# A change to a kernel

A Trainium2 kernel in raw Bass. Each change is traced through the code before it is run; then its result is given, and at the end why.

## The inputs

From the reference program:

~~~python
D_MODEL = 1024
BATCH = 1
SEQ = 1024
DEPTH = 1
DEC_BATCH = 8
DEC_SEQ = 8
PAST_LEN = 1024
PAGE_SIZE = 128
D_CONV = D_MODEL // 2
CONV_WIDTH = 3
N_HEADS = 8
HEAD_DIM = 64
D_ATT = N_HEADS * HEAD_DIM
D_FF = 4 * D_MODEL
Q_BLOCK = 128
RMS_EPS = 1e-6
SB_BIAS_INIT = -8.0
SPLIT_POINTS = (D_CONV, 2 * D_CONV, 3 * D_CONV,
                3 * D_CONV + D_ATT, 3 * D_CONV + 2 * D_ATT, 3 * D_CONV + 3 * D_ATT,
                3 * D_CONV + 3 * D_ATT + D_MODEL)
D_IN = 3 * D_CONV + 3 * D_ATT + 2 * D_MODEL
kernel_name = "hybrid_shortconv_stickbreaking_step"
_drawn_inputs = setup_inputs
def setup_inputs(seed: int = 0) -> dict:
    key = jax.random.key(seed)
    ks = jax.random.split(key, 20)
    n_pages = PAST_LEN // PAGE_SIZE
    n_used = DEC_BATCH * n_pages
    n_pool = n_used + n_used // 4
    f32 = jnp.float32
    x_prompt = jax.random.normal(ks[0], (BATCH, SEQ, D_MODEL), f32)
    x_sample = jax.random.normal(ks[1], (DEC_BATCH, DEC_SEQ, D_MODEL), f32)
    cache_k = jax.random.normal(ks[2], (DEPTH, n_pool, PAGE_SIZE, N_HEADS, HEAD_DIM), f32)
    cache_v = jax.random.normal(ks[3], (DEPTH, n_pool, PAGE_SIZE, N_HEADS, HEAD_DIM), f32)
    state_conv = jax.random.normal(ks[4], (DEPTH, DEC_BATCH, CONV_WIDTH - 1, D_CONV), f32)
    page_table = jax.random.permutation(ks[5], n_pool)[:n_used].astype(jnp.int32).reshape(DEC_BATCH, n_pages)
    norm1_w = 1.0 + 0.02 * jax.random.normal(ks[6], (DEPTH, D_MODEL), f32)
    w_in = jax.random.normal(ks[7], (DEPTH, D_MODEL, D_IN), f32) * D_MODEL ** -0.5
    conv_w = jax.random.normal(ks[8], (DEPTH, CONV_WIDTH, D_CONV), f32) * CONV_WIDTH ** -0.5
    w_proj_conv = jax.random.normal(ks[9], (DEPTH, D_CONV, D_MODEL), f32) * D_CONV ** -0.5
    w_proj_attn = jax.random.normal(ks[10], (DEPTH, D_ATT, D_MODEL), f32) * D_ATT ** -0.5
    att_bias = SB_BIAS_INIT + 0.1 * jax.random.normal(ks[16], (DEPTH, N_HEADS), f32)
    w_out = jax.random.normal(ks[11], (DEPTH, D_MODEL, D_MODEL), f32) * D_MODEL ** -0.5
    norm2_w = 1.0 + 0.02 * jax.random.normal(ks[12], (DEPTH, D_MODEL), f32)
    w_up = jax.random.normal(ks[13], (DEPTH, D_MODEL, D_FF), f32) * D_MODEL ** -0.5
    w_down = jax.random.normal(ks[14], (DEPTH, D_FF, D_MODEL), f32) * D_FF ** -0.5
    norm_f_w = 1.0 + 0.02 * jax.random.normal(ks[15], (D_MODEL,), f32)
    return {"x_prompt": x_prompt, "x_sample": x_sample, "cache_k": cache_k, "cache_v": cache_v,
            "state_conv": state_conv, "page_table": page_table, "norm1_w": norm1_w, "w_in": w_in,
            "conv_w": conv_w, "w_proj_conv": w_proj_conv, "w_proj_attn": w_proj_attn,
            "att_bias": att_bias, "w_out": w_out,
            "norm2_w": norm2_w, "w_up": w_up, "w_down": w_down, "norm_f_w": norm_f_w}
def setup_inputs(seed=0):
    import zlib
    import numpy as np
    out = dict(_drawn_inputs(seed))
    spreads = {}
    factors = {'cache_k': 5.94,
     'cache_v': 4.694,
     'w_proj_attn': 4.687,
     'att_bias': 8.0,
     'norm2_w': 3.39,
     'norm_f_w': 2.846}
    for name, (base, spread) in spreads.items():
        noise = np.random.default_rng([zlib.crc32(name.encode()), seed]).standard_normal(out[name].shape)
        drawn = base * np.exp(spread * noise) if base else spread * noise
        out[name] = __import__('jax').numpy.asarray(drawn.astype(out[name].dtype))
    for name, factor in factors.items():
        out[name] = (out[name] * factor).astype(out[name].dtype)
    return out
~~~

## The kernel

This version passes the check below. Parts that the changes do not touch are left out, as marked.

~~~python
from contextlib import ExitStack
import collections
import itertools
import concourse.bass as bass
from concourse import mybir
F32 = mybir.dt.float32
F32R = mybir.dt.float32r
I32 = mybir.dt.int32
ALU = mybir.AluOpType
ACT = mybir.ActivationFunctionType
P = 128
EPS = 1e-6
Z_MAX = 40.0
MASKED = -1e30
Q, K, V, C, U, B = range(6)
# ... lines 16 to 22 stand in the diff
def hybrid_layer(nc, x_prompt, x_sample, cache_k, cache_v, state_conv, page_table, norm1_w, w_in, conv_w,
                 w_proj_conv, w_proj_attn, att_bias, w_out, norm2_w, w_up, w_down, norm_f_w,
                 y_prompt, y_sample, k_prompt, v_prompt, conv_prompt, k_sample, v_sample, conv_sample):
    _, SEQ, D = x_prompt.shape
    NSEQ, NEW, _ = x_sample.shape
    _, N_POOL, PAGE, NH, HD = cache_k.shape
    N_PAGES = page_table.shape[1]
    DC = state_conv.shape[3]
    D_FF = w_up.shape[2]
    SMP = NSEQ * NEW
    NTOK = SEQ + SMP
    KT = D // P
    NB = SEQ // P
    NPAIR = NH * HD // P
    PAST = N_PAGES * PAGE
# ... lines 38 to 43 stand in the diff
    COL_GC, COL_GA = 3 * DC + 3 * NH * HD, 3 * DC + 3 * NH * HD + D
    xp = x_prompt.rearrange("o (a p) n -> p (o a) n", p=P)
# ... lines 46 to 48 left out
    ck = cache_k.rearrange("o n p h d -> (o n) p (h d)")
    cv = cache_v.rearrange("o n p h d -> (o n) p (h d)")
# ... lines 51 to 59 left out
    with ctx:
        cursor = [(nc.sbuf_base + 31) // 32 * 32]
        def place(name, shape, dt, at=None):
            size = 4
            for n in shape[1:]:
                size *= n
            off = cursor[0] if at is None else at
            if at is None:
                cursor[0] += (size + 31) // 32 * 32
# ... lines 69 to 78 stand in the diff
        AT_W2 = AT_CW + 3 * NPAIR
        N_COL = AT_W2 + KT
# ... lines 81 to 83 left out
        pages = place("pages", [1, NSEQ * N_PAGES], I32)
# ... lines 85 to 89 left out
        WIDE = KT * NTOK
# ... lines 91 to 100 left out
        br = place("br", [P, WIDE], F32)
# ... lines 102 to 133 left out
        qs = place("qs", [P, NPAIR * SMP], F32)
        ks = place("ks", [P, NPAIR * SMP], F32)
        vs = place("vs", [SMP, NPAIR * P], F32)
# ... lines 137 to 144 left out
        tl = [place(f"tl{s}", [P, GRAN * 2 * P], F32R) for s in range(NT)]
        stage = [place(f"stage{s}", [P, GRAN * P], F32) for s in range(2)]
        otmp = place("otmp", [P, 2 * P], F32)
        ends = place("ends", [P, NPAIR * N_END], F32)
        zc = [place(f"zc{s}", [P, SEQ], F32) for s in range(NZ)]
        assert cursor[0] <= r4
        kx.append(place("kx1", [P, NTOK], F32R))
        qz = [place(f"qz{h}", [P, SEQ], F32R) for h in range(2)]
# ... lines 153 to 160 stand in the diff
        swT = place("swT", [P, (N_PAGES + 1) * P], F32)
        end_rows = place("end_rows", [NPAIR * N_END, P], F32)
# ... lines 163 to 170 left out
        def blocks(t, n=P):
            return t.rearrange("p (k n) -> p k n", n=n)
        ps = ctx.enter_context(nc.psum_tensor("ps", [P, 8 * 512], F32))
# ... lines 174 to 180 left out
        def bank(b, a=0, e=512):
            return ps[:, b * 512 + a:b * 512 + e]
        ZB, TURN, AVB = 3, 5, 7
        SUM = (2, 7)
        credits = []
        def sem(name, credit=0):
            s = ctx.enter_context(nc.semaphore(name))
            if credit:
                credits.append((s, credit))
            return s
        consts_in = sem("consts_in")
        const_step = sem("const_step")
        w1_in, bias_in = sem("w1_in"), sem("bias_in")
# ... lines 194 to 219 left out
        conv_out, conv_in, qz_zero = sem("conv_out"), sem("conv_in"), sem("qz_zero")
        ends_made, ends_turned, end_rows_made, ends_out = (sem(n) for n in ("ends_made", "ends_turned", "end_rows_made", "ends_out"))
# ... lines 222 to 228 stand in the diff
        swt_made = sem("swt_made")
        so_full, so_copied, so_made = sem("so_full"), sem("so_copied"), sem("so_made")
# ... lines 231 to 259 left out
        order = []
# ... lines 261 to 321 left out
        def head_pair(i):
# ... lines 323 to 328 left out
            def dense_halves(n):
                seen = sum(work(m) for m in range(FIRST, n + 1))
                while n >= FIRST and len(late) < 2 * N_LATE and seen * 2 * N_LATE >= (len(late) + 1) * total * AHEAD:
                    half = len(late) % 2
# ... lines 333 to 375 left out
            else:
                half = [0]
# ... lines 378 to 418 left out
        beside = collections.defaultdict(list)
# ... lines 420 to 428 left out
        for j in range(NITER):
            last = j == NITER - 1
            for g in range(GRAN):
                beside[starts[j] + (2 * g + 3 if j == 0 else 4 * g + 5)].append(("s_logits", j, g))
            at = chain[j]
            beside[at].extend([("s_new", j), ("s_cap", j)])
            beside[at + 1].append(("s_softplus", j))
            beside[at + 2].append(("s_suffix", j))
            beside[at + 4].append(("s_weights", j))
            for t in range(3):
                beside[at + 6 + t].append(("s_turn_w", j, t))
# ... lines 440 to 446 stand in the diff
                    beside[at + after].append(("load", "k", j + 2, g))
            for n, after in enumerate((13, 15) if last else (15, 22)):
                beside[at + after].append(("s_out", j, n))
        over = chain[-1] + 12
        for k, after in enumerate((0, 1, 1, 2, 2, 3, 3, 4)):
            beside[over + after].append(("b_split", k))
        beside[over + 5].append(("b_split_sample",))
        beside[over + 2].append(("gates_back", 0))
        beside[over + 3].append(("gates_back", 1))
        beside[over + 7].append(("sigmoids", 0))
        for h in range(N_BESIDE, N_GATE):
# ... lines 458 to 464 stand in the diff
        FREED = [e for e in DENSE if e[1] not in (V, C)]
        free_no = {e: n for n, e in enumerate(FREED)}
        HIGH = [e for e in DENSE if e[1] in (Q, K)]
        high_no = {e: n for n, e in enumerate(HIGH)}
# ... lines 469 to 472 left out
        TURNS = [e for e in order if e[0] in ("k_out", "v_out", "turn")]
# ... lines 474 to 483 left out
        def chunk_read(eng, i, k, c):
            if k in (V, C):
                eng.wait_ge(dense_copied, i * 6 + 3 * (k - V) + c + 1)
            else:
                eng.wait_ge(dense_free, free_no[i, k, c] + 1 + 3)
        def bank_free(eng, i, k, c):
            if i == 0 and (k, c) in AFTER:
                chunk_read(eng, 0, *AFTER[k, c])
            elif i == 0 and k in (Q, K):
                pass
            elif k == Q:
# ... lines 495 to 507 stand in the diff
                eng.wait_ge(logits_done, group - 1)
        def key_use(j):
            return 0 if j == 0 else 2 * j - 1
        def value_use(j):
            return 2 * NITER - 1 if j == NITER - 1 else 2 * j + 2
        SB = 2 + SEQ
# ... lines 514 to 624 left out
        def _(sp_):
            def weight_tile(slot, views, wait):
                sp_.wait_ge(w_split, wait)
                apart(sp_)
                dst = blocks(raw[slot])
# ... lines 630 to 633 left out
            def load_x(n):
                b, z = X_LOADS[n]
                if b < NB:
                    sp_.dma_start(blocks(xr, D)[:, b:z, :], xp[:, b:z, :]).then_inc(x_in[n], 16)
                else:
                    sp_.dma_start(xr[0:SMP, NB * D:(NB + 1) * D], xs).then_inc(x_in[n], 16)
            def store_rows(i, tile, j):
# ... lines 641 to 644 left out
                if j < 2:
                    sp_.dma_start(prompt[:, j * GRAN:(j + 1) * GRAN, ds(i * P, P)], blocks(stage[s])).then_inc(stage_out[s], 16)
                else:
                    sp_.dma_start(sample[:, ds(i * P, P)], stage[s][0:SMP, 0:P]).then_inc(stage_out[s], 16)
            def in_tile(n):
# ... lines 650 to 653 left out
                    f, k = divmod(n - 6 * NPAIR, 2)
                    weight_tile(n % 2, halves(win, 0, f * P + (COL_GC, COL_GA)[k]), n + 1)
# ... lines 656 to 666 stand in the diff
                sp_.dma_start(gates[t], gst[t % 2][:, :]).then_inc(gate_out[t % 2], 16)
            def gates_back(f):
# ... lines 669 to 686 left out
            with nc.allow_non_contiguous_dma(reason="small constants"):
                sp_.dma_start(pages[:, :], page_table.rearrange("b n -> (b n)").rearrange("(o n) -> o n", o=1)).then_inc(consts_in, 16)
                sp_.dma_start(bias_p[:, :], att_bias.to_broadcast([P, NH])).then_inc(consts_in, 16)
# ... lines 690 to 693 left out
            for e in order:
                if e[0] in ("dense", "first_half") and e[3] == 0:
                    in_tile(e[1] * 6 + e[2] + 2)
                elif e[0] == "k_out":
                    store_rows(e[1], K, e[2])
                    if e[2] == 1 and 0 < e[1] <= 2:
                        chunk_read(sp_, e[1] - 1, B, 2)
                        apart(sp_)
                        sp_.dma_start(convs[e[1] - 1], br[:, home(e[1] - 1):home(e[1] - 1) + NTOK]).then_inc(conv_out, 16)
                elif e[0] == "v_out":
                    store_rows(e[1], V, e[2])
                elif e[0] == "gate":
                    _, t, c, half = e
                    if c == 0 and half == 0:
                        in_tile(6 * NPAIR + t + 2)
                    if c == 1 and half == 0 and t > 0:
# ... lines 710 to 718 stand in the diff
                    for i in range(2):
                        sp_.dma_start(br[:, b_source(i)], convs[i]).then_inc(conv_in, 16)
                elif e[0] == "gates_back":
                    gates_back(e[1])
                elif e[0] == "load":
# ... lines 724 to 739 stand in the diff
                in_tile(base + f)
                gates_back(f)
# ... lines 742 to 749 left out
            for n, tile in enumerate(TILES):
                sp_.wait_ge(w_split, 6 * NPAIR + 3 * KT + n + (n < 2))
                apart(sp_)
                for s, view in enumerate(tail_views(tile)):
                    dst = blocks(raw[n % 3])[:, s * 4:s * 4 + 4, :] if tile[0] == "up" else raw[n % 3][:, s * 512:s * 512 + 512]
                    sp_.dma_start(dst, view).then_inc(raw_in[n % 3], 16)
# ... lines 756 to 781 left out
        def _(pool):
# ... lines 783 to 786 left out
            def step(ins):
                steps[0] += 1
                ins.then_inc(const_step, 1)
                pool.wait_ge(const_step, steps[0])
# ... lines 791 to 814 left out
                split(0, t, None)
                split_lo(t, t)
# ... lines 817 to 836 stand in the diff
                split(1, s, (dense_done, dense_no[0, s, 2] + 1))
                split_lo(s, 2 + s)
# ... lines 839 to 873 left out
        def _(pe):
            mm, tr = nc.tensor.matmul, nc.tensor.transpose
# ... lines 876 to 908 left out
            def turn_bank(e):
                n = turn_no[e]
                if n >= 2:
                    was = TURNS[n - 2]
                    if was[0] == "turn":
                        pe.wait_ge(tl_made, w_no[was] + 1)
                    else:
                        pe.wait_ge(stage_made, was[1] * 6 + 3 * (was[0] == "v_out") + was[2] + 1)
                return TURN + n % 2
            def s_turn_bank(e):
# ... lines 919 to 935 stand in the diff
                    pe.wait_ge(w_split, i * 6 + k + 1 + 2)
                    bank_free(pe, i, k, c)
                    product(bank(c, 0, width_of(c)), wh[k % 2], wl[k % 2], range(KT), xh, xl, CH[c]).then_inc(dense_done, 1)
# ... lines 939 to 952 left out
                elif e[0] == "x_end":
                    pe.wait_ge(cols_in, 16 * N_COLS_IN)
                    tr(bank(ZB, 0, N_COL), col_rows[:, :], ident[0:N_COL, 0:N_COL]).then_inc(cols_turned, 1)
                elif e[0] == "gate":
                    _, t, c, half = e
# ... lines 958 to 984 left out
                elif e[0] == "k_out":
                    tb = turn_bank(e) * 512
# ... lines 987 to 992 left out
                elif e[0] == "v_out":
                    tb = turn_bank(e) * 512
# ... lines 995 to 1015 left out
                elif e[0] == "turn":
                    _, i, u, j = e
                    a, z = groups(u)[j]
                    tb = turn_bank(e)
# ... lines 1020 to 1024 left out
                elif e[0] == "av":
# ... lines 1026 to 1034 left out
                    for b in range(a, z):
# ... lines 1036 to 1038 left out
                        mm(bank(AVB, x, 2 * P), v, th[s][:, at + x:at + 2 * P], start=(b == 0), stop=False)
                        ins = mm(bank(AVB, x, 2 * P), v, tl[s][:, at + x:at + 2 * P], start=False, stop=(b == top))
                    ins.then_inc(turned_used, 1)
                elif e[0] == "p1_end":
                    p1_over(pe)
                    pe.wait_ge(ends_made, 2 * NPAIR)
# ... lines 1045 to 1078 stand in the diff
                    if t == 0:
                        pe.wait_ge(s_w, j + 1)
                    tb = s_turn_bank(e)
                    for b in range(GRAN * t, min(GRAN * (t + 1), N_PAGES + 1)):
                        m = P if b < N_PAGES else SMP
                        ins = tr(ps[0:m, tb * 512 + (b % GRAN) * P:tb * 512 + (b % GRAN) * P + P], zs_c[:, b * P:b * P + m], ident[:, :])
# ... lines 1085 to 1112 stand in the diff
                    tb = s_turn_bank(e)
                    tr(bank(tb, 0, P), so[n][:, :], ident[:, :]).then_inc(s_turned, 1)
            base = 6 * NPAIR + 2 * KT + 2
            for f in range(KT):
                pe.wait_ge(w_split, base + f + 1)
                for c in range(3):
                    d = 3 * f + c
                    if d < 2:
                        pe.wait_ge(so_made, 2 * NITER)
# ... lines 1122 to 1220 left out
        def _(act):
# ... lines 1222 to 1238 left out
            def evac(i, k, c):
                a, z = CH[c]
                src = bank(dense_bank(i, k, c), 0, (min(z, SEQ) if k == Q else z) - a)
# ... lines 1242 to 1281 left out
            for e in order:
# ... lines 1283 to 1307 left out
                elif e[0] in ("k_out", "v_out"):
# ... lines 1309 to 1316 left out
                    tb = (TURN + turn_no[e] % 2) * 512
# ... lines 1318 to 1336 left out
                elif e[0] == "turn":
# ... lines 1338 to 1344 left out
                    A(blocks(th[n % NT], 2 * P)[:, 0:z - a, x:x + P], blocks(bank(TURN + turn_no[e] % 2, 0, (z - a) * P)),
                      ACT.Copy).then_inc(th_made, 1)
                elif e[0] == "out":
# ... lines 1348 to 1353 left out
                    A(otmp[r, :], ps[o, AVB * 512:AVB * 512 + 2 * P], ACT.Copy).then_inc(otmp_made, 1)
                elif e[0] == "p1_end":
                    p1_over(act)
                    act.wait_ge(ends_turned, 1)
                    A(end_rows[:, :], ps[0:NPAIR * N_END, 2 * 512:2 * 512 + P], ACT.Copy).then_inc(end_rows_made, 1)
                    act.wait_ge(end_rows_made, 1)
                    for i in range(NPAIR):
# ... lines 1361 to 1373 stand in the diff
                    if k == 0:
                        act.wait_ge(so_full, 2 * NITER)
                        act.wait_ge(ends_out, 16 * 2 * NPAIR)
                        act.wait_ge(conv_in, 16 * 2)
                    A(bh[:, x], br[:, b_source(k)], ACT.Copy).then_inc(b_hi, 1)
                elif e[0] == "b_split_sample":
                    act.wait_ge(so_made, 2 * NITER)
                    A(b_sample(bh), b_sample(br), ACT.Copy).then_inc(b_hi, 1)
                elif e[0] == "sigmoids":
                    sigmoids(e[1])
                elif e[0] == "s_softplus":
                    j = e[1]
                    act.wait_ge(s_zc, j + 1)
                    A(sp_s[:, :], zs_c[:, :], ACT.Exp).then_inc(s_exp, 1)
                    act.wait_ge(s_exp, j + 1)
                    A(sp_s[:, :], sp_s[:, :], ACT.Ln, bias=1.0).then_inc(s_sp, 1)
                elif e[0] == "s_weights":
                    j = e[1]
                    act.wait_ge(s_arg, j + 1)
                    A(zs_c[:, :], zs_c[:, :], ACT.Exp).then_inc(s_w, 1)
                elif e[0] == "s_turn_w":
                    _, j, t = e
                    n, w = (P, 512) if t < 2 else (SMP, P)
# ... lines 1397 to 1403 stand in the diff
            gate_evac(6 * KT - 1)
            for f in range(KT):
                for c in range(3):
# ... lines 1407 to 1410 left out
                    A(mh[:, f * HW + a:f * HW + z], gb[2 * f % KT][:, a:z], ACT.Copy).then_inc(m_hi, 1)
            act.preload_act_table_set("sqrt_and_others")
            squares = 0
            for e in tail:
                if e[0] == "norm":
                    b = e[1]
                    n, r, x = rows_in(b), stat[b], xn_of(b)
                    own = x1[0:n, b * D:(b + 1) * D]
                    act.wait_ge(step_free, step_no[-1, b, 1] + 1 + 6)
                    if b == NB:
                        A(x[0:SMP, :], x1[SMP:P, b * D:(b + 1) * D], ACT.Copy).then_inc(low_moved, 1)
                        act.wait_ge(low_added, 1)
                    A(x[0:n, :], own, ACT.Square, accum_out=r[0:n, 0:1]).then_inc(n_squared, 1)
# ... lines 1424 to 1474 left out
        def _(v):
# ... lines 1476 to 1491 left out
            def evac(i, k, c):
                a, z = CH[c]
                src = bank(dense_bank(i, k, c), 0, z - a)
# ... lines 1495 to 1532 left out
            def b_evac(i, c):
# ... lines 1534 to 1538 left out
                V_.tensor_tensor(br[:, ds(at + a, z - a)], bank(c, 0, z - a), br[:, ds(at + a, z - a)], ALU.mult).then_inc(dense_free, 1)
            def conv(i, w):
                if w == 0:
                    return
                if w == 2:
                    V_.tensor_copy(ends[:, ds(i * 2 + AT_CW, 2)], vcu[:, SEQ:SEQ + 2]).then_inc(ends_made, 1)
                    V_.tensor_copy(ends[:, ds(i * N_OLD, N_OLD)].rearrange("p (b w) -> p b w", w=2),
                                   vcu[:, SB:NV].rearrange("p (b x) -> p b x", x=2 + NEW)[:, :, NEW:NEW + 2]).then_inc(ends_made, 1)
                outs, ins_, wc = taps(i, w)
                for q in range(2):
                    if w == 1:
                        v.wait_ge(tap_made, 2 * i + q + 1)
                    else:
                        v.wait_ge(conv_step, i * CONV_STEPS + 1 + q + 1)
# ... lines 1553 to 1565 stand in the diff
                    n = dense_no[e[1:]]
                    if n > 0:
# ... lines 1568 to 1570 left out
                elif e[0] == "x_block":
# ... lines 1572 to 1574 left out
                    V_.tensor_tensor(blocks(xl, NTOK)[:, :, b * P:b * P + n], blocks(ps[:, at:at + D])[:, :, 0:n],
                                     f32(blocks(xh, NTOK)[:, :, b * P:b * P + n]), ALU.subtract).then_inc(xl_done, 1)
# ... lines 1577 to 1604 left out
                elif e[0] == "low":
# ... lines 1606 to 1611 left out
                    V_.tensor_tensor(blocks(tl[s], 2 * P)[:, 0:z - a, x:x + P], blocks(bank(TURN + turn_no[turn] % 2, 0, (z - a) * P)),
                                     f32(blocks(th[s], 2 * P)[:, 0:z - a, x:x + P]), ALU.subtract).then_inc(tl_made, 1)
                elif e[0] == "v_split":
# ... lines 1615 to 1617 left out
                    if e[2] < 2:
                        src = stage[s][:, :].rearrange("p (b h d) -> p b h d", h=2, d=HD)
                        dst = vhl[:, e[2] * GRAN * 2 * P:(e[2] + 1) * GRAN * 2 * P].rearrange("p (b x d) -> p b x d", x=4, d=HD)
                        V_.tensor_copy(dst[:, :, 0:4:3, :], src).then_inc(vh_made, 1)
                        v.wait_ge(vh_made, i * 2 + e[2] + 1)
                        V_.tensor_tensor(dst[:, :, 1:3, :], src, f32(dst[:, :, 0:4:3, :]), ALU.subtract).then_inc(v_made, 1)
                    else:
                        V_.tensor_copy(vs[:, ds(i * P, P)], stage[s][0:SMP, 0:P]).then_inc(v_made, 1)
                elif e[0] == "out":
                    u = e[2]
                    h, t = UNIT[u]
                    r = slice(h * HD, h * HD + HD)
                    v.wait_ge(otmp_made, i * NB + u // 2 + 1)
                    V_.tensor_tensor(br[r, ds(i * NTOK + (4 * NTOK + t // 2 * (2 * P)), 2 * P)], ps[r, AVB * 512:AVB * 512 + 2 * P],
# ... lines 1632 to 1657 stand in the diff
                elif e[0] == "b_split":
                    x = b_part(e[1])
                    v.wait_ge(b_hi, e[1] + 1)
                    V_.tensor_tensor(bl[:, x], br[:, b_source(e[1])], f32(bh[:, x]), ALU.subtract).then_inc(b_lo, 1)
                elif e[0] == "b_split_sample":
                    v.wait_ge(b_hi, KT + 1)
                    V_.tensor_tensor(b_sample(bl), b_sample(br), f32(b_sample(bh)), ALU.subtract).then_inc(b_lo, 1)
                elif e[0] == "s_suffix":
# ... lines 1666 to 1668 left out
                    V_.tensor_tensor_scan(rev, rev, rev, 0.0, ALU.add, ALU.bypass).then_inc(s_suffix, 1)
                    v.wait_ge(s_suffix, j + 1)
                    V_.tensor_tensor(zs_c[:, :], zs_c[:, :], sp_s[:, :], ALU.subtract).then_inc(s_arg, 1)
# ... lines 1672 to 1683 stand in the diff
                v.wait_ge(m_hi, d + 1)
                m, e = gb[2 * f % KT], min(z, SEQ)
                ins = V_.tensor_tensor(ml[:, f * SEQ + a:f * SEQ + e], m[:, a:e], f32(mh[:, f * HW + a:f * HW + e]), ALU.subtract)
# ... lines 1687 to 1689 left out
            for d in range(3 * KT):
# ... lines 1691 to 1694 left out
                V_.tensor_tensor(gc, bank(2 + 2 * (d % 2), 0, z - a), gc, ALU.mult).then_inc(gated_c, 1)
                V_.tensor_tensor(ga, bank(3 + 2 * (d % 2), 0, z - a), ga, ALU.mult).then_inc(gated_a, 1)
# ... lines 1697 to 1700 left out
                V_.tensor_tensor(gc, gc, ga, ALU.add).then_inc(m_made, 1)
# ... lines 1702 to 1797 left out
def kernel(**inputs):
# ... lines 1799 to 1801 left out
    xp, xs, page = inputs["x_prompt"].shape, inputs["x_sample"].shape, inputs["cache_k"].shape
    dc = inputs["state_conv"].shape[3]
    paged = (1, xp[0], xp[1] // page[2], page[2], page[3], page[4])
    new = (1, xs[0], xs[1], page[3], page[4])
# ... lines 1806 to 1818 left out
~~~

## The check

Each version is built for the chip and then run in the instruction-level simulator with its race detector on. The run must end, and the outputs must be finite and agree with the reference within bounds. A version can fail by a data race, a semaphore race, a deadlock, NaN or inf, wrong values, a read of memory that it has not written, or a refusal by the build. The simulator fills memory that was never written with NaN and refuses most reads of bytes that still belong to an earlier tile.

## Change 1, to the kernel above

~~~diff
--- before.py
+++ after.py
@@ -16,7 +16,7 @@
 GRAN = 4
 N_CONST = 2
 N_COLS_IN = 6
-N_IDENT, N_EARLY, N_STEPS = 2, 5, 78
+N_IDENT, N_EARLY, N_STEPS = 2, 5, 76
 CONV_STEPS = 5
 def ds(start, size):
     return bass.ds(start, size)
@@ -38,6 +38,7 @@
     KEYS = PAST + SMP
     NQ = D_FF // D
     NITER = NSEQ // 2
+    HALF = NH * HD // 2
     assert PAGE == P and 2 * HD == P and DC == NPAIR * P and NB == 8 and PAST == 8 * P and 2 * NEW * NSEQ == P
     CH = [(0, 364), (364, 728), (728, NTOK)]
     COL = {Q: 3 * DC, K: 3 * DC + D // 2, V: 3 * DC + D, C: DC, U: 2 * DC, B: 0}
@@ -69,10 +70,11 @@
             return nc.alloc_sbuf_tensor_at(name, shape, dt, offset=off)
         ident = place("ident", [P, P], F32)
         ones = place("ones", [P, P], F32)
+        TILE = 4 * NEW
         diag_cap = place("diag_cap", [P, P], F32)
-        new_cap = place("new_cap", [P, NITER * SMP], F32)
+        new_cap = place("new_cap", [P, 2 * SMP], F32)
         bias_p = place("bias_p", [P, NH], F32)
-        bias_s = place("bias_s", [P, 1], F32)
+        bias_s = place("bias_s", [P, 2], F32)
         N_OLD = 2 * NSEQ
         N_END = 2 + 2 * NSEQ
         AT_CW = NPAIR * N_OLD
@@ -153,8 +155,8 @@
         assert cursor[0] <= nc.sbuf_usable_end, cursor[0] - nc.sbuf_usable_end
         cursor[0] = scratch
         cache = [place(f"cache{s}", [P, GRAN * NPAIR * P], F32) for s in range(4)]
-        TILE = 4 * NEW
-        qblk = place("qblk", [P, 2 * NPAIR * TILE], F32)
+        qblk = place("qblk", [P, 4 * 2 * TILE], F32)
+        qpad = place("qpad", [P, NH * TILE], F32)
         kct = [place(f"kct{s}", [P, NPAIR * 512], F32) for s in range(2)]
         zs_c = place("zs_c", [P, KEYS], F32)
         sp_s = place("sp_s", [P, KEYS], F32)
@@ -222,7 +224,7 @@
         page_in = [sem(f"page_in{s}") for s in range(4)]
         qblk_zero, qblk_made = sem("qblk_zero"), sem("qblk_made")
         s_turned = sem("s_turned")
-        kct_act, kct_dve = sem("kct_act"), sem("kct_dve")
+        kct_made, qpad_zero, qpad_made = sem("kct_made"), sem("qpad_zero"), sem("qpad_made")
         logits_done, sums_done = sem("logits_done"), sem("sums_done")
         new_z_read, s_zc = sem("new_z_read"), sem("s_zc")
         s_exp, s_sp, s_suffix, s_arg, s_w = (sem(n) for n in ("s_exp", "s_sp", "s_suffix", "s_arg", "s_w"))
@@ -440,7 +442,7 @@
             for g, after in enumerate((9, 10, 11, 12) if last else (10, 12, 16, 19)):
                 beside[at + after].append(("sums", j, g))
                 if g % 2:
-                    beside[at + after].append(("s_new_sum", j, g // 2))
+                    beside[at + after].append(("s_copy", j, g // 2))
                 if j == NITER - 2:
                     beside[at + after].append(("load", "v", j + 1, g))
                 elif not last:
@@ -458,7 +460,7 @@
             order.append(next(gate_half))
             order.extend(beside.pop(h, ()))
         assert not beside
-        S_TURNS = [e for e in order if e[0] in ("page", "s_turn_w", "s_new", "s_out")]
+        S_TURNS = [e for e in order if e[0] in ("s_turn_w", "s_new", "s_out")]
         s_no = {e: n for n, e in enumerate(S_TURNS)}
         DENSE = [e[1:] for e in order if e[0] in ("dense", "first_half")]
         dense_no = {e: n for n, e in enumerate(DENSE)}
@@ -495,13 +497,8 @@
                 eng.wait_ge(dense_free, i * 12 + c + 1)
             else:
                 chunk_read(eng, i, k - 1, c)
-        def by_dve(t):
-            return t % 2 == 1
         def kct_copied(eng, j, t):
-            if by_dve(t):
-                eng.wait_ge(kct_dve, j * (2 * GRAN) + (t + 1) // 2)
-            else:
-                eng.wait_ge(kct_act, j * (2 * GRAN) + t // 2 + 1)
+            eng.wait_ge(kct_made, j * 4 * GRAN + t + 1)
         def kct_free(eng, j, t):
             group = j * GRAN + t // GRAN
             if group >= 2:
@@ -656,11 +653,21 @@
                 else:
                     f = n - 6 * NPAIR - 2 * KT
                     weight_tile(n % 2, [wpc[:, 0:4, ds(f * P, P)], wpa[:, 0:4, ds(f * P, P)]], n + 1)
-            def page_group(j, g, src, use):
-                numbers = [sp_.value_load(pages[0:1, ds(j * (2 * N_PAGES) + g * GRAN + n, 1)]) for n in range(GRAN)]
-                for n, page in enumerate(numbers):
-                    sp_.dma_start(cache[g][:, n * NPAIR * P:(n + 1) * NPAIR * P].rearrange("p (o n) -> p o n", o=1),
-                                  src[ds(page, 1), :, :].rearrange("o p n -> p o n")).then_inc(page_in[g], 16)
+            def key_group(j, g):
+                b, c = j // 2, j % 2 * (HALF)
+                for q in range(2):
+                    numbers = [sp_.value_load(pages[0:1, ds((4 * b + a) * N_PAGES + 2 * g + q, 1)]) for a in range(4)]
+                    for a, page in enumerate(numbers):
+                        sp_.dma_start(cache[g][a * 32:a * 32 + 32, q * 2 * 512:(q + 1) * 2 * 512].rearrange("p (k c) -> p k c", k=4),
+                                      ck[ds(page, 1), :, c:c + HALF].rearrange("o (k p) c -> p (o k) c", p=32)).then_inc(page_in[g], 16)
+            def value_group(j, g):
+                b, c = j // 2, j % 2 * (HALF)
+                for q in range(2):
+                    numbers = [sp_.value_load(pages[0:1, ds((4 * b + g) * N_PAGES + 4 * q + a, 1)]) for a in range(4)]
+                    for a, page in enumerate(numbers):
+                        at = (4 * q + a) * (HALF)
+                        sp_.dma_start(cache[g][:, at:at + HALF].rearrange("p (o n) -> p o n", o=1),
+                                      cv[ds(page, 1), :, c:c + HALF].rearrange("o p n -> p o n")).then_inc(page_in[g], 16)
             def gate_store(t):
                 sp_.wait_ge(gate_free, 3 * t + 3)
                 apart(sp_)
@@ -710,9 +717,9 @@
                         gate_store(t - 1)
                 elif e[0] == "p1_end":
                     with nc.allow_non_contiguous_dma(reason="small constants"):
-                        for n in range(P // NEW):
-                            sp_.dma_start(bias_s[n * NEW:(n + 1) * NEW, :],
-                                          att_bias[:, n // 4 * 2 + n % 2:n // 4 * 2 + n % 2 + 1].to_broadcast([NEW, 1])).then_inc(bias_in, 16)
+                        for h in range(NH):
+                            sp_.dma_start(bias_s[h % 4 * TILE:(h % 4 + 1) * TILE, h // 4:h // 4 + 1],
+                                          att_bias[:, h:h + 1].to_broadcast([TILE, 1])).then_inc(bias_in, 16)
                     sp_.wait_ge(consts_in, 16 * N_CONST)
                     p1_over(sp_)
                     sp_.wait_ge(conv_out, 16 * 2)
@@ -724,16 +731,16 @@
                     _, what, j, g = e
                     if what == "k":
                         if j == 1:
-                            sp_.wait_ge(s_turned, s_no["page", 0, GRAN * g + GRAN - 1] + 1)
+                            kct_copied(sp_, 0, GRAN * g + GRAN - 1)
                         elif j >= 2:
                             sp_.wait_ge(sums_done, (j - 2) * GRAN + g + 1)
-                        page_group(j, g, ck, key_use(j))
+                        key_group(j, g)
                     else:
                         if j < NITER - 1:
-                            sp_.wait_ge(s_turned, s_no["page", j + 1, GRAN * g + GRAN - 1] + 1)
+                            kct_copied(sp_, j + 1, GRAN * g + GRAN - 1)
                         else:
                             sp_.wait_ge(sums_done, (j - 1) * GRAN + g + 1)
-                        page_group(j, g, cv, value_use(j))
+                        value_group(j, g)
             gate_store(2 * KT - 1)
             base = 6 * NPAIR + 2 * KT
             for f in range(2, KT):
@@ -817,20 +824,20 @@
             def cap_of(n):
                 return ones[:, n * NEW:(n + 1) * NEW]
             for m in range(P // NEW):
-                n = m // 2 % 2
-                cap = cap_of(n) if m in (0, 2) else cap_of(2)
+                n = m % 4
+                cap = cap_of(n) if m < 4 else cap_of(4)
                 step(g.memset(cap, 0.0))
                 step(g.affine_select(out=cap, in_=cap, compare_op=ALU.is_gt, fill=1.0, base=-NEW * m,
                                      pattern=[[-1, NEW]], channel_multiplier=1))
                 step(g.affine_select(out=cap, in_=cap, compare_op=ALU.is_ge, fill=1.0, base=NEW - 1 + NEW * m,
                                      pattern=[[0, NEW]], channel_multiplier=-1))
-                if m not in (0, 2):
+                if m >= 4:
                     step(g.tensor_tensor(cap_of(n), cap_of(n), cap, ALU.mult))
-            step(g.tensor_scalar(ones[:, 0:2 * NEW], ones[:, 0:2 * NEW], MASKED, Z_MAX, ALU.mult, ALU.add))
+            step(g.tensor_scalar(ones[:, 0:4 * NEW], ones[:, 0:4 * NEW], MASKED, Z_MAX, ALU.mult, ALU.add))
             step(g.memset(new_cap[:, :], MASKED))
-            for j in range(NITER):
-                for n in range(2):
-                    at = j * SMP + (2 * j + n) * NEW
+            for b in range(2):
+                for n in range(4):
+                    at = b * SMP + (4 * b + n) * NEW
                     step(g.tensor_copy(new_cap[:, at:at + NEW], cap_of(n)))
             step(g.memset(ones[:, :], 1.0))
             for s in range(2):
@@ -919,17 +926,13 @@
                 n = s_no[e]
                 if n >= 2:
                     was = S_TURNS[n - 2]
-                    if was[0] == "page":
-                        kct_copied(pe, was[1], was[2])
-                    elif was[0] == "s_turn_w":
+                    if was[0] == "s_turn_w":
                         pe.wait_ge(swt_made, was[1] * 3 + was[2] + 1)
                     elif was[0] == "s_new":
                         pe.wait_ge(new_z_read, was[1] + 1)
                     else:
                         pe.wait_ge(so_made, was[1] * 2 + was[2] + 1)
                 return TURN + n % 2
-            def own_queries(n, p):
-                return qblk[:, (n * NPAIR + p) * TILE:(n * NPAIR + p + 1) * TILE]
             for e in order:
                 if e[0] == "dense":
                     _, i, k, c = e
@@ -1045,34 +1048,31 @@
                     tr(ps[0:NPAIR * N_END, 2 * 512:2 * 512 + P], ends[:, :], ident[:, :]).then_inc(ends_turned, 1)
                     pe.wait_ge(ks_made, NPAIR)
                     pe.wait_ge(v_made, 3 * NPAIR)
-                elif e[0] == "page":
-                    _, j, t = e
-                    g, a = t // GRAN, t % GRAN
-                    if a == 0:
-                        pe.wait_ge(page_in[g], key_use(j) * 64 + 64)
-                    tb = s_turn_bank(e)
-                    for p in range(NPAIR):
-                        ins = tr(bank(tb, p * P, (p + 1) * P), cache[g][:, (a * NPAIR + p) * P:(a * NPAIR + p + 1) * P], ident[:, :])
-                    ins.then_inc(s_turned, 1)
                 elif e[0] == "s_logits":
                     _, j, g = e
-                    n, half = g // 2, g % 2
-                    kct_copied(pe, j, GRAN * g + GRAN - 2)
                     kct_copied(pe, j, GRAN * g + GRAN - 1)
                     if g == 0:
                         if j:
                             pe.wait_ge(s_zc, j)
-                        pe.wait_ge(qblk_made, j * 4 + 4)
-                    for p in range(NPAIR):
-                        ins = mm(ps[p * TILE:(p + 1) * TILE, (ZB + half) * 512:(ZB + half + 1) * 512], own_queries(n, p),
-                                 kct[g % 2][:, p * 512:(p + 1) * 512], start=(n == 0), stop=(n == 1))
+                        pe.wait_ge(qblk_made, (j + 1) * 16)
+                    keys = kct[g % 2][:, :].rearrange("p (m c x) -> p c m x", m=8, c=8)
+                    at = ZB * 512 + g * 2 * P
+                    for f in range(2):
+                        for h in range(4):
+                            own = (h * 2 + f) * TILE
+                            ins = mm(ps[h * TILE:(h + 1) * TILE, at:at + 2 * P], qblk[:, own:own + TILE], keys[:, h * 2 + f, :, :],
+                                     start=(f == 0), stop=(f == 1))
                     ins.then_inc(logits_done, 1)
                 elif e[0] == "s_new":
+                    j = e[1]
+                    if j % 2 == 0:
+                        pe.wait_ge(qpad_made, j + 2)
                     tb = s_turn_bank(e)
-                    for n in range(2):
-                        for p in range(NPAIR):
-                            ins = mm(ps[p * TILE:(p + 1) * TILE, tb * 512:tb * 512 + SMP], own_queries(n, p), ks[:, p * SMP:(p + 1) * SMP],
-                                     start=(n == 0), stop=(n == 1))
+                    for h in range(4):
+                        head = j % 2 * 4 + h
+                        own = head * TILE
+                        ins = mm(ps[h * TILE:(h + 1) * TILE, tb * 512:tb * 512 + SMP], qpad[:, own:own + TILE],
+                                 ks[:, head // 2 * SMP:(head // 2 + 1) * SMP], start=True, stop=True)
                     ins.then_inc(s_turned, 1)
                 elif e[0] == "s_turn_w":
                     _, j, t = e
@@ -1085,28 +1085,27 @@
                     ins.then_inc(s_turned, 1)
                 elif e[0] == "sums":
                     _, j, g = e
-                    n, half = g // 2, g % 2
-                    if n == 0:
-                        pe.wait_ge(swt_made, j * 3 + half + 1)
-                    if half == 0 and j:
+                    n = g // 2
+                    if g == 0:
+                        pe.wait_ge(swt_made, j * 3 + 3)
+                    if g % 2 == 0 and j:
                         pe.wait_ge(so_copied, j * 2 - 1 + n)
-                    if half == 0 and n == 0 and j == 0:
+                    if g == 0 and j == 0:
                         pe.wait_ge(end_rows_made, 1)
-                    pe.wait_ge(page_in[g], value_use(j) * 64 + 64)
-                    for a in range(GRAN):
-                        for p in range(NPAIR):
-                            at = (half * GRAN + a) * P + p * TILE
-                            ins = mm(ps[p * TILE:(p + 1) * TILE, SUM[n] * 512:SUM[n] * 512 + P], swT[:, at:at + TILE],
-                                     cache[g][:, (a * NPAIR + p) * P:(a * NPAIR + p + 1) * P], start=(half == 0 and a == 0), stop=False)
+                    pe.wait_ge(page_in[g], value_use(j) * 128 + 128)
+                    to = SUM[n] * 512 + g % 2 * HD
+                    for t in range(N_PAGES):
+                        for h in range(4):
+                            at, c = t * P + h * TILE, t * 4 * HD + h * HD
+                            ins = mm(ps[h * TILE:(h + 1) * TILE, to:to + HD], swT[:, at:at + TILE], cache[g][:, c:c + HD],
+                                     start=(t == 0), stop=False)
                     ins.then_inc(sums_done, 1)
-                elif e[0] == "s_new_sum":
-                    _, j, n = e
-                    pe.wait_ge(swt_made, j * 3 + 3)
-                    for p in range(NPAIR):
-                        at = N_PAGES * P + p * TILE
-                        ins = mm(ps[p * TILE:(p + 1) * TILE, SUM[n] * 512:SUM[n] * 512 + P], swT[0:SMP, at:at + TILE], vs[:, p * P:(p + 1) * P],
+                    for h in range(4):
+                        at, c = N_PAGES * P + h * TILE, (j % 2 * 4 + h) * HD
+                        ins = mm(ps[h * TILE:(h + 1) * TILE, to:to + HD], swT[0:SMP, at:at + TILE], vs[:, c:c + HD],
                                  start=False, stop=True)
-                    ins.then_inc(so_full, 1)
+                    if g % 2:
+                        ins.then_inc(so_full, 1)
                 elif e[0] == "s_out":
                     _, j, n = e
                     pe.wait_ge(so_copied, j * 2 + n + 1)
@@ -1361,13 +1360,6 @@
                         new, own = AT_CW + i * 2, i * N_OLD
                         act.dma_start(cp[:, i * P:(i + 1) * P], end_rows[new:new + 2, :]).then_inc(ends_out, 16)
                         act.dma_start(cs[:, i * P:(i + 1) * P], end_rows[own:own + N_OLD, :]).then_inc(ends_out, 16)
-                elif e[0] == "page":
-                    _, j, t = e
-                    if not by_dve(t):
-                        kct_free(act, j, t)
-                        act.wait_ge(s_turned, s_no[e] + 1)
-                        A(blocks(kct[t // GRAN % 2][:, :], 512)[:, :, t % GRAN * P:(t % GRAN + 1) * P],
-                          blocks(bank(TURN + s_no[e] % 2)), ACT.Copy).then_inc(kct_act, 1)
                 elif e[0] == "b_split":
                     k = e[1]
                     x = b_part(k)
@@ -1397,7 +1389,7 @@
                     tb = (TURN + s_no[e] % 2) * 512
                     act.wait_ge(s_turned, s_no[e] + 1)
                     A(swT[0:n, t * 512:t * 512 + w], ps[0:n, tb:tb + w], ACT.Copy).then_inc(swt_made, 1)
-                elif e[0] == "s_new_sum":
+                elif e[0] == "s_copy":
                     _, j, n = e
                     act.wait_ge(so_full, j * 2 + n + 1)
                     A(so[n][:, :], ps[:, SUM[n] * 512:SUM[n] * 512 + P], ACT.Copy).then_inc(so_copied, 1)
@@ -1553,13 +1545,19 @@
                     V_.scalar_tensor_tensor(out=outs[q], in0=ins_[q], scalar=wc, in1=outs[q], op0=ALU.mult,
                                             op1=ALU.add).then_inc(conv_step, 1)
             def own_q(j):
-                for n in range(2):
+                b, c = j // 2, j % 2 * 2
+                for h in range(2):
+                    for f in range(2):
+                        r = slice(h * HD + f * 32, h * HD + f * 32 + 32)
+                        for a in range(4):
+                            dst = qblk[a * 32:a * 32 + 32, :].rearrange("p (w h f x) -> p w h f x", w=2, h=2, f=2)[:, :, h, f, a * NEW:(a + 1) * NEW]
+                            src = blocks(qs[r, :], SMP)[:, c:c + 2, (4 * b + a) * NEW:(4 * b + a + 1) * NEW]
+                            V_.tensor_copy(dst, src).then_inc(qblk_made, 1)
+                if j % 2 == 0:
                     for h in range(2):
                         r = slice(h * HD, h * HD + HD)
-                        own = n * 2 * NEW + h * NEW
-                        dst = qblk[r, n * NPAIR * TILE:(n + 1) * NPAIR * TILE].rearrange("p (w x) -> p w x", x=TILE)[:, :, own:own + NEW]
-                        src = qs[r, :].rearrange("p (w x) -> p w x", x=SMP)[:, :, ds(j * (2 * NEW) + n * NEW, NEW)]
-                        V_.tensor_copy(dst, src).then_inc(qblk_made, 1)
+                        V_.tensor_copy(qpad[r, :].rearrange("p (w h x) -> p w h x", w=NPAIR, h=2)[:, :, h, :],
+                                       blocks(qs[r, :], SMP)[:, :, b * TILE:(b + 1) * TILE]).then_inc(qpad_made, 1)
             for e in order:
                 i = e[1] if len(e) > 1 else 0
                 if e[0] in ("dense", "first_half"):
@@ -1632,26 +1630,30 @@
                                      otmp[r, :], ALU.add).then_inc(o_made, 1)
                 elif e[0] == "p1_end":
                     p1_over(v)
-                    v.wait_ge(bias_in, 16 * (P // NEW))
+                    v.wait_ge(bias_in, 16 * NH)
                     v.wait_ge(const_step, N_STEPS)
                     V_.memset(qblk[:, :], 0.0).then_inc(qblk_zero, 1)
                     v.wait_ge(qblk_zero, 1)
                     v.wait_ge(qs_made, NPAIR)
+                    V_.memset(qpad[:, :], 0.0).then_inc(qpad_zero, 1)
+                    v.wait_ge(qpad_zero, 1)
                     own_q(0)
                 elif e[0] == "page":
                     _, j, t = e
-                    if by_dve(t):
-                        kct_free(v, j, t)
-                        v.wait_ge(s_turned, s_no[e] + 1)
-                        V_.tensor_copy(blocks(kct[t // GRAN % 2][:, :], 512)[:, :, t % GRAN * P:(t % GRAN + 1) * P],
-                                       blocks(bank(TURN + s_no[e] % 2))).then_inc(kct_dve, 1)
+                    g, a = t // GRAN, t % GRAN
+                    if j == 0 and t == 0:
+                        v.wait_ge(ends_turned, 1)
+                    kct_free(v, j, t)
+                    if a == 0:
+                        v.wait_ge(page_in[g], key_use(j) * 128 + 128)
+                    V_.transpose(kct[g % 2][:, a * 512:(a + 1) * 512], cache[g][:, a * 512:(a + 1) * 512]).then_inc(kct_made, 1)
                 elif e[0] == "s_cap":
                     j = e[1]
                     new = "s_new", j
                     v.wait_ge(s_turned, s_no[new] + 1)
-                    V_.scalar_tensor_tensor(out=zs_c[:, PAST:KEYS], in0=bank(TURN + s_no[new] % 2, 0, SMP), scalar=bias_s[:, 0:1],
-                                            in1=new_cap[:, ds(j * SMP, SMP)], op0=ALU.add, op1=ALU.min).then_inc(new_z_read, 1)
-                    V_.tensor_scalar(zs_c[:, 0:PAST], ps[:, ZB * 512:ZB * 512 + PAST], bias_s[:, 0:1], Z_MAX,
+                    V_.scalar_tensor_tensor(out=zs_c[:, PAST:KEYS], in0=bank(TURN + s_no[new] % 2, 0, SMP), scalar=bias_s[:, j % 2:j % 2 + 1],
+                                            in1=new_cap[:, j // 2 * SMP:(j // 2 + 1) * SMP], op0=ALU.add, op1=ALU.min).then_inc(new_z_read, 1)
+                    V_.tensor_scalar(zs_c[:, 0:PAST], ps[:, ZB * 512:ZB * 512 + PAST], bias_s[:, j % 2:j % 2 + 1], Z_MAX,
                                      ALU.add, ALU.min).then_inc(s_zc, 1)
                     if j + 1 < NITER:
                         own_q(j + 1)
@@ -1672,12 +1674,13 @@
                 elif e[0] == "s_out":
                     _, j, n = e
                     v.wait_ge(s_turned, s_no[e] + 1)
-                    for h in range(2):
-                        r = slice(h * HD, h * HD + HD)
-                        own = n * 2 * NEW + h * NEW
-                        src = bank(TURN + s_no[e] % 2, 0, P)[r, :].rearrange("p (w x) -> p w x", x=TILE)[:, :, own:own + NEW]
-                        dst = blocks(br[r, :], NTOK)[:, NPAIR:2 * NPAIR, ds(j * (2 * NEW) + (SEQ + n * NEW), NEW)]
-                        ins = V_.tensor_copy(dst, src)
+                    c = NPAIR + j % 2 * 2
+                    for a in range(2):
+                        q = 2 * n + a
+                        turned = bank(TURN + s_no[e] % 2, 0, P)[a * HD:a * HD + HD, :].rearrange("p (w h q x) -> p w h q x", w=2, h=2, q=4)
+                        for h in range(2):
+                            to = SEQ + (j // 2 * 4 + q) * NEW
+                            ins = V_.tensor_copy(blocks(br[h * HD:h * HD + HD, :], NTOK)[:, c:c + 2, to:to + NEW], turned[:, :, h, q, :])
                     ins.then_inc(so_made, 1)
             def m_low(d):
                 f, (a, z) = d // 3, CH[d % 3]
~~~

### Trace

1. Hunks in order.
   - N_STEPS goes from 78 to 76, and HALF = 256 is new.
   - new_cap goes to [P,128] and bias_s to [P,2]; TILE moves up.
   - qblk is [P,256] as before; qpad [P,256] is new in the scratch area.
   - Semaphores kct_act and kct_dve become kct_made, qpad_zero and qpad_made.
   - "s_new_sum" becomes "s_copy", and "page" leaves S_TURNS.
   - SP gets `key_group` and `value_group`, 8 DMAs each on page_in[g], and 8 bias DMAs.
   - Pool's cap loop is regrouped by four.
   - PE loses "page"; s_logits, s_new and sums are rewritten on banks 3/4, 5/6 and 2/7.
   - ACT loses its page copies.
   - DVE changes own_q, transposes pages, and changes s_cap and s_out.

2. Is 76 the right Pool count? The 16 trips of m each take three steps. The multiply was taken for 14 values of m and is now taken for 12 (`if m >= 4`). The copies were 4×2 and are now 2×4, both 8. The difference is −2, so 76 agrees. cap_of(4) is ones[:,32:40], scratch that `memset(ones, 1.0)` rewrites. The scaling over 0:32 covers the four kept caps.

3. Do the caps match the rows? New rows are h*32 + q*8 + x, so 8-row block m belongs to sequence m%4, which is `n = m % 4`. For b=1, n=3 the copy lands at 64+56=120..127, the last columns of new_cap. s_cap reads `j // 2 * SMP`. bias_s row block h%4, column h//4 is read as column j%2. The wait is 16*NH = 128 for 8 DMAs. All consistent.

4. Key loads. For j=0, g=0, q=1, a=3 the page index is 3*8+1, sequence 3 page 1. The destination is cache[0][96:128, 1024:2048], viewed as k=4, c=256. The source view `"o (k p) c -> p (o k) c"` merges o and k; the page stride 65536 equals 4×16384, so the merge is regular. Partition 32a+p holds key 32k+p. For j=3 the indices are b=1, c=256, the last four sequences and upper heads.

5. page_in counts. Each use of slot g is 8×16=128. The uses are key 0, 1, 3, 5 and value 2, 4, 6, 7. Waits are `key_use(j) * 128 + 128` and `value_use(j) * 128 + 128`. Can two uses be in flight on one semaphore? The Trainium skill (DMA) warns that a later DMA's early increments can satisfy an earlier wait. Here k(1) waits `kct_copied(sp_, 0, 4g+3)`, whose transposes already waited for the full 128. The v load waits likewise, and k(2) waits sums_done (0)*4+g+1, after PE waited value_use(0). No overlap remains.

6. Is the DVE transpose right? The Trainium skill (VectorE) says the vector transpose handles independent 32×32 blocks. Each call covers [128,512], 16 blocks per quadrant, both operands in SBUF and both fp32; the page does not state a dtype limit. Input column m*256 + cc*32 + r on partition 32a+x becomes kct[32a+r, m*256 + cc*32 + x]. The PE view `"p (m c x) -> p c m x"` at c=h*2+f gives 8×32=256 keys in order m*32+x, that is pages 2g and 2g+1 in natural order. They go to columns g*256, so g=0,1 use bank 3 and g=2,3 bank 4. No matmul crosses a bank.

7. qblk contraction. qblk index (w*4+h*2+f)*32 equals (head*2+f)*32. Rows a*32.. receive qs rows h*64+f*32.. only at columns a*8..a*8+7; the rest stays zero from the memset. Summing f=0,1 gives rows h*32+a*8+x for each sequence alone. The copy count is 2·2·4=16, and PE waits `(j + 1) * 16`. Every nonzero place is rewritten each j. Input and output start on quadrant boundaries with 32 rows.

8. PSUM flags in logits. Each h is its own quadrant. At g=1 the start clears bits in bank 3 after g=0 has finished both f, and the PSUM page says that clearing touches bits and not data. Nothing is lost.

9. Could own_q(1) overwrite qblk while logits(0) still read it? It follows s_cap(0), which waits s_turned of s_new(0). The Trainium skill (TensorE) states that matmuls start and complete in program order, and s_new follows the four logits. The ZB reads of s_cap rest on the same fact.

10. qpad. It is zeroed, waited for, and filled in own_q(0) (2 increments) and own_q(2) (4). PE waits j+2: 2 and 4. own_q(2) follows s_cap(1), after s_new(1) is complete. Columns head*32, rows of one half, against ks of pair head//2: correct for j=3 with heads 4..7.

11. kct slots. kct_made reaches j*16+t+1. Group 2 waits logits_done 1 before reusing slot 0; group 15 waits 14, covering group 13. s_logits(j,0) waits s_zc j, and s_cap(j-1) comes before it in the common order. Pages of group 2 lie later than s_logits(j,0) by the printed offsets (4g+5, or 2g+3 for j=0). SP's v(j,g) waits page(j+1,4g+3), as it did through s_turned. The old chain already needed the kct copies before it. No new backward edge appears.

12. Sums. value_group(j,g) puts sequence 4b+g, page t at t*256. PE takes swT[:, t*128+h*32] against cache[g][:, t*256+h*64], into columns (g%2)*64. Rows of other sequences are finite and unused. g=0 waits `j * 3 + 3`; the t=2 turn is at +8 and sums at +9 or +10. The new-key matmul uses vs columns (j%2*4+h)*64 with K=64 and closes the group before g=1 starts in that bank. sums_done is placed before the new-key matmuls, which do not read cache. so_full comes on odd g, two per j, as s_copy and `2 * NITER` expect.

13. Is swT overwritten early? sums(j,3) now reads blocks t=0..7, so it must precede s_turn_w(j+1,0) in PE order. They sit at chain[j]+19 and chain[j+1]+6. chain is left out. The printed pages, 16 per j, and logits at up to starts+17 make a spacing under 14 unlikely, but it is not shown.

14. s_out. Transposed rows a*64+d, columns (w,h,q,x); q=2n+a is picked and written to br pair NPAIR+j%2*2+w, half h. For n=1, a=1, j=3 the target is SEQ+56, the last sample. PSUM to SBUF with 64 rows starting at 0 or 64 is one PSUM input. The last copy signals on an in-order engine.

15. S_TURNS without pages: the reuse waits cover turn_w, s_new and s_out by name, and parity uses s_no on every engine. The first transpose into kct waits ends_turned, which keeps PE's read of ends ahead if they share bytes. Does qpad's 1024 bytes, zeroed without that wait, reach ends? The placing of scratch is left out, as is the limit after so, and new_cap's 512-byte saving is outside it.

16. Weighing. Every count, layout and order printed agrees. The riskiest new access is DVE writing kct through the block transpose; `kct_free` and `kct_copied(pe, j, GRAN * g + GRAN - 1)` close it. The residue is the hidden overlay and chain spacing. The forecast is a pass.

Verdict before the run: it passes the check (chance of passing: 81 in 100).

### Result

The version passed the check.

## Why change 1 passed

A near version failed with a data race:

~~~text
RaceCondition: Single-core race (core 0)
WRITE(kct1_146) without proper synchronization with prior op READ(ends_131) which is PE instruction #2842, but this WRITE is only synchronized with PE instructions through #2817.
Prior Instruction I-7898 :  PE Matmult wait:S[ends_made]>=8 out=[dt.float32@ps_set+1024:[[4096, 72], [1, 128]]] in=[dt.float32@ident_49_set:[[128, 128], [1, 128]], dt.float32@ends_131_set:[[72, 128], [1, 72]]] start_tensor_calc=True stop_tensor_calc=True is_transpose=True tile_size=(128, 128) tile_position=(0, 0)  update:S[ends_turned]++1
[cut]
~~~

From that version to this one:

~~~diff
--- before.py
+++ after.py
@@ -1642,4 +1642,6 @@
                     _, j, t = e
                     g, a = t // GRAN, t % GRAN
+                    if j == 0 and t == 0:
+                        v.wait_ge(ends_turned, 1)
                     kct_free(v, j, t)
                     if a == 0:
~~~

The change moves the page turning from PE to DVE. Before it, every copy into kct waited on `s_turned` from a PE transpose that PE issued after its `ends` transpose, so the write was ordered behind that read. In the near version the new `V_.transpose(kct[g % 2]...)` waits only on `kct_free`, which is empty for the first two groups, and on `page_in`. Neither says that PE has finished reading `ends`.

The near version's message names the pair: WRITE(kct1_146) against READ(ends_131) by the PE Matmult that waits `S[ends_made]>=8` and updates `S[ends_turned]++1`. So kct1 lies on bytes of `ends`, and DVE was synchronised with PE only through #2817, short of #2842.

The differing lines, `if j == 0 and t == 0:` and `v.wait_ge(ends_turned, 1)`, make DVE wait for that very increment before its first page transpose. DVE issues its page transposes in order, so the later write into kct1 at group 1 is covered too. The rule comes from the message: a write by one engine over bytes of an earlier tensor must be synchronised with another engine's earlier read of those bytes. Between the loads, the page transposes and the logits, the handoffs hold through `kct_made`, `logits_done` and `page_in` at 128 per use.

The trace in hindsight. Step 15 decided it: it named the `ends_turned` wait and the PE read of `ends`, though only with "if they share bytes"; the near run shows that kct1 does. Step 16 credits `kct_free` and `kct_copied` instead and leaves the deciding wait out. Its claim that those two close the access is false: the near version has both and still raced on kct1. Step 11 calls the offsets printed when only those of `s_logits` are; the offsets of the pages are left out. Steps 13 and 15 rested on left-out lines, the chain spacing and the scratch placing; the pass settles both for the simulator, so neither an early swT overwrite nor a qpad overlap was reported. Step 6's point about the dtype of the DVE transpose is settled by the build and simulator only; a chip run is not run.

To carry over. When work moves to another engine and its old semaphore chain goes, check the first write into each overlaid buffer for a wait on the last reader of the bytes beneath, since the removed chain may have been the only thing ordering them.
